# A change to a kernel

A Trainium2 kernel in raw Bass. Each change is traced through the code before it is run; then its result is given, and at the end why.

## The inputs

From the reference program:

~~~python
D_MODEL = 1024
BATCH = 1
SEQ = 512
DEPTH = 2
DEC_BATCH = 8
DEC_SEQ = 4
PAST_LEN = 1024
PAGE_SIZE = 128
HEAD_DIM = 64
R_HEADS = 4
R_WIDTH = R_HEADS * HEAD_DIM
R_DECAY_LORA = 32
R_AAA_LORA = 32
R_GATE_LORA = 64
R_PROJ = 3 * R_WIDTH + R_DECAY_LORA + R_AAA_LORA + R_GATE_LORA
R_SPLITS = [R_WIDTH, 2 * R_WIDTH, 3 * R_WIDTH, 3 * R_WIDTH + R_DECAY_LORA,
            3 * R_WIDTH + R_DECAY_LORA + R_AAA_LORA]
R_GN_EPS = 64e-5
S_Q_HEADS = 8
S_KV_HEADS = 2
S_GROUP = S_Q_HEADS // S_KV_HEADS
S_WIDTH = S_Q_HEADS * HEAD_DIM
S_KV_WIDTH = S_KV_HEADS * HEAD_DIM
S_PROJ = S_WIDTH + 2 * S_KV_WIDTH
WINDOW = 128
ATTN_BLOCK = 128
REL_BUCKETS = 32
REL_MAX_EXACT = 16
REL_MAX_DIST = 128
NEG_INF = -1e30
G_HEADS = 4
G_WIDTH = G_HEADS * HEAD_DIM
G_CONV = 4
G_CHUNK = 64
G_PROJ = 4 * G_WIDTH + 2 * G_HEADS
G_NORM_EPS = 1e-6
MIX_WIDTH = R_WIDTH + S_WIDTH + G_WIDTH
PROJ_DIM = R_PROJ + S_PROJ + G_PROJ
D_FF = 2816
LN_EPS = 1e-5
DN_ALPHA = (2 * DEPTH) ** 0.25
~~~

The reference program's inputs, by name, type and shape:

~~~text
x_prompt: float32 [1, 512, 1024]
x_sample: float32 [8, 4, 1024]
state_rwkv: float32 [2, 8, 4, 64, 64]
state_rwkv_shift: float32 [2, 8, 896]
cache_swa_k: float32 [2, 8, 128, 2, 64]
cache_swa_v: float32 [2, 8, 128, 2, 64]
state_gdn: float32 [2, 8, 4, 64, 64]
state_gdn_conv: float32 [2, 8, 3, 768]
ffn1_w_in: float32 [2, 1024, 5632]
ffn1_w_out: float32 [2, 2816, 1024]
ln1_g: float32 [2, 1024]
ln1_b: float32 [2, 1024]
w_in: float32 [2, 1024, 2696]
rwkv_mu: float32 [2, 896]
rwkv_w0: float32 [2, 256]
rwkv_w_up: float32 [2, 32, 256]
rwkv_a0: float32 [2, 256]
rwkv_a_up: float32 [2, 32, 256]
rwkv_g_up: float32 [2, 64, 256]
rwkv_k_k: float32 [2, 256]
rwkv_k_a: float32 [2, 256]
rwkv_r_k: float32 [2, 4, 64]
rwkv_gn_g: float32 [2, 256]
rwkv_gn_b: float32 [2, 256]
swa_sinks: float32 [2, 8]
rel_table: float32 [32, 8]
gdn_conv_w: float32 [2, 4, 768]
gdn_a_log: float32 [2, 4]
gdn_dt_bias: float32 [2, 4]
gdn_norm_g: float32 [2, 64]
w_out: float32 [2, 1024, 1024]
ln2_g: float32 [2, 1024]
ln2_b: float32 [2, 1024]
ffn2_w_in: float32 [2, 1024, 5632]
ffn2_w_out: float32 [2, 2816, 1024]
ln3_g: float32 [2, 1024]
ln3_b: float32 [2, 1024]
~~~

## The kernel

This version passes the check below. Parts that the changes do not touch are left out, as marked.

~~~python
from contextlib import ExitStack
import numpy as np
import concourse.bass as bass
from concourse import mybir
F32 = mybir.dt.float32
F32R = mybir.dt.float32r
ALU = mybir.AluOpType
ACT = mybir.ActivationFunctionType
AX = mybir.AxisListType
P = 128
D_MODEL, SEQ, DEPTH, DEC_BATCH, DEC_SEQ = 1024, 512, 2, 8, 4
HD = 64
HEADS = 4
R_PROJ, S_PROJ, G_PROJ = 896, 768, 1032
PROJ = R_PROJ + S_PROJ + G_PROJ
D_FF = 2816
# ... lines 17 to 21 left out
KC = D_MODEL // P
FC = D_FF // P
PC = (PROJ + P - 1) // P
LAST_W = PROJ - (PC - 1) * P
# ... lines 26 to 28 left out
N_FFN_IN, N_FFN_OUT = 2 * FC, 3 * KC
BASE_F1I = 0
BASE_F1O = BASE_F1I + N_FFN_IN
BASE_PJ = BASE_F1O + N_FFN_OUT
BASE_WO = BASE_PJ + PC
BASE_F2I = BASE_WO + KC
# ... lines 35 to 57 left out
def constants():
# ... lines 59 to 70 left out
    incl, strict, after = j <= t, j < t, j > t
# ... lines 72 to 90 left out
    for pair in range(2):
        for f in range(P):
            sel[2 * pair + f // HD, pair, f] = 1
# ... lines 94 to 107 left out
M_CST = M_PROJ + PC * NT
# ... lines 109 to 127 left out
M_WORK = 2 * FC * NT
M_FREE = M_WORK + 8 * NT
assert M_FREE + 8 + 6 * P <= ARENA
assert INV_W + 3 * INV_B <= 6 * NT and P <= 8 * 2 * P + 2 * NKEY_S
assert M_TAIL <= M_WORK
START = {"mm_done": 2, "wl_done": 2, "h_done": 2, "z_done": 2, "sq_summed": 2, "z_summed": 1, "xl_done": KC,
         "proj_e": 2, "proj_d": 2}
# ... lines 135 to 141 stand in the diff
    return {e: k + 1 for k, e in enumerate(events)}
INV_PE = in_order([("turned",)]
                  + [e for li in range(1, len(LEVELS)) for e in
                     [("low", li, 0), ("low", li, 1)] + ([("low_s",)] if li == 1 else [("next_s",)] if li == 2 else [])
                     + [(name, li, g) for name in ("t", "v") for g in range(2)]]
                  + [("corner", 0), ("corner", 1), ("side", 0), ("side", 1)])
INV_V = in_order([("start",)]
# ... lines 149 to 153 left out
PER_LAYER.update({"a_in": 2, "a_ln": 8, "a_mm": 2, "a_t": 2, "attn": 5, "attn_h": 5, "attn_l": 5, "attn_out": 32,
# ... lines 155 to 161 left out
                  "lw": 4, "m0_t": 2, "m_next": 16, "neg_max": 5, "newton_end": 8, "par_in": 576, "prep": 4,
# ... lines 163 to 169 left out
def trunk(nc, A, O, layers=DEPTH):
    with ExitStack() as ctx:
# ... lines 172 to 184 left out
        hh = shared.enter_context(nc.sbuf_tensor("hh", [P, FC, NT], F32R))
        hl = shared.enter_context(nc.sbuf_tensor("hl", [P, FC, NT], F32R))
        work = shared.enter_context(nc.sbuf_tensor("work", [P, 8, NT], F32))
        shared.close()
        ar = sb("ar", [P, ARENA])
        s1, s2, nmu, rstd = (work[:, 4 + k, :] for k in range(4))
# ... lines 191 to 195 left out
        def chunk(t, c):
            return t[:, bass.ds(c, 1), 0:NT].rearrange("p a n -> p (a n)")
        LN_SLOT = (0, DEPTH + 1, 2 * DEPTH + 1)
        def affine(k, slot, c):
            return lnp[:, k:k + 1, bass.ds(slot, 1), bass.ds(c, 1)].rearrange("p k a c -> p (k a c)")
        def affine_cols(slot):
            return lnp[:, :, bass.ds(slot, 1), :].rearrange("p k a c -> p (a c) k")
        def col(b, k, n=1):
            return ps[:, b + 1, NH + k:NH + k + n]
        sems, counted = {}, {}
        def sem(name):
            if name not in sems:
                sems[name] = ctx.enter_context(nc.semaphore(name))
            return sems[name]
        def tick(name, by=1):
            counted[name] = counted.get(name, 0) + by
            return sem(name), by
        def at(lay, name, k):
            return lay * PER_LAYER.get(name, 1000) + START.get(name, 0) + k
        def last(lay, name):
            return at(lay, name, counted[name])
        passed = sem("passed")
# ... lines 218 to 225 left out
        w_proj = A["w_in"].rearrange("l (k p) n -> p l k n", p=P)
# ... lines 227 to 229 left out
        proj = ar[:, M_PROJ:M_PROJ + PC * NT].rearrange("p (c n) -> p c n", c=PC)
# ... lines 231 to 313 left out
        def _(sp):
            sp.dma_start(keep[:, :], A["consts"][:, 0:C_KEEP]).then_inc(x_in[0], 16)
            for i in range(TILES):
                sp.dma_start(xin[:, i, :], A["x_prompt"][:, i * P:(i + 1) * P, :].rearrange("b p d -> (b p) d")).then_inc(x_in[min(i, 2)], 16)
            sp.dma_start(xin_s, A["x_sample"].rearrange("b t d -> (b t) d")).then_inc(x_in[2], 16)
            def load(lay, g, u, src):
                sp.wait_ge(sem("wl_done"), at(lay, "wl_done", g + u - 1))
                sp.dma_start(raw[u % 2][:, 0:src.shape[1], 0:src.shape[2]], src).then_inc(raw_in[u % 2], 16)
            def columns(w, lay, blocks, col, width=P):
                return w[:, bass.ds(lay, 1), blocks[0]:blocks[1], bass.ds(col, width)].rearrange("p l k n -> p (l k) n")
            def ffn_weights(lay, n, base):
                with sp.Fori(0, FC) as f:
                    for u, half in enumerate((0, D_FF)):
                        load(lay, base + f * 2, u, columns(w_ffn_in[n], lay, (0, KC), f * P + half))
                with sp.Fori(0, KC // 2) as d:
                    for u in range(6):
                        b0 = sum(G_OUT_BLOCKS[:u % 3])
                        load(lay, base + N_FFN_IN + d * 6, u,
                             columns(w_ffn_out[n], lay, (b0, b0 + G_OUT_BLOCKS[u % 3]), d * (2 * P) + u // 3 * P))
            def one_layer(lay):
                ffn_weights(lay, 0, BASE_F1I)
                for u in range(2):
                    load(lay, BASE_PJ, u, columns(w_proj, lay, (0, KC), u * P))
                sp.wait_ge(sem("mm_done"), at(lay, "mm_done", BASE_PJ))
                sp.sem_inc(passed, 1)
                for u in range(2):
                    load(lay, BASE_PJ + 2, u, columns(w_proj, lay, (0, KC), (2 + u) * P))
# ... lines 341 to 346 stand in the diff
                for h in range(8):
                    get(bias_p[:, h, :], bass.AP(bias_rows.tensor, h * P * ROW + P - 1, [[ROW - 1, P], [1, 2 * P]]))
                get(ar[:, M_BIAS + 8 * 2 * P:M_PAR], bias_samp)
                get(par("sinks"), A["swa_sinks"][bass.ds(lay, 1), :].broadcast_to([P, 8]))
                get(par("sinks_s"), sink_samp[bass.ds(lay, 1), :, :].rearrange("a p j -> (a p) j"))
                get(shift_rows, A["state_rwkv_shift"][bass.ds(lay, 1), :, :].rearrange("a b n -> (a b) n"))
                get(conv_rows, A["state_gdn_conv"][bass.ds(lay, 1), :, :, :].rearrange("a b r n -> (a b r) n"))
# ... lines 354 to 358 left out
                    get(par("lora")[o:o + n, :], A[name][bass.ds(lay, 1), :, :].rearrange("a k n -> (a k) n"))
                for name in ("a0", "k_k", "k_a", "gn_g", "gn_b"):
                    get(par(name), A["rwkv_" + name][bass.ds(lay, 1), :].rearrange("a (c p) -> p (a c)", p=P), True)
                for c in range(2):
                    get(par("r_k")[:, c:c + 1], A["rwkv_r_k"][bass.ds(lay, 1), 2 * c:2 * c + 2, :].rearrange("a h (d x) -> (a h d) x", x=1), True)
                    get(par("norm_g")[64 * c:64 * c + 64, :], A["gdn_norm_g"][bass.ds(lay, 1), :].rearrange("a (d x) -> (a d) x", x=1), True)
                for j in range(4):
# ... lines 366 to 372 stand in the diff
                load(lay, BASE_PJ + PC - 2, 1, columns(w_proj, lay, (0, KC), (PC - 1) * P, LAST_W))
                for u in range(2):
                    load(lay, BASE_WO, u, columns(w_mix, lay, (0, KC), u * P))
                def put(dst, src, name="states_out"):
                    sp.dma_start(dst, src).then_inc(*tick(name, 16))
                def out(name, lay):
# ... lines 379 to 383 left out
                sp.wait_ge(sem("tail_s"), at(lay, "tail_s", 4))
# ... lines 385 to 392 left out
                sp.wait_ge(sem("vt_copied"), at(lay, "vt_copied", 2))
                put(out("p_swa_k", lay).rearrange("a b w j d -> (a b w) (j d)"), ko, "attn_out")
                put(out("p_swa_v", lay).rearrange("a b w j d -> (a b w) (j d)"), vt[:, TILES - 1, :], "attn_out")
                for q in range(4):
                    gd, c = q // 2, q % 2
                    ov = overlays(gd)
                    sp.wait_ge(sem("gram_masked"), at(lay, "gram_masked", 10 * (q + 1)))
                    sp.sem_inc(passed, 1)
                    sp.wait_ge(sem("tok_copied"), at(lay, "tok_copied", 5 * (q + 1)))
                    dst = (ov["s0"] if gd else ov["sl"]).rearrange("p (b n) -> p b n", b=DEC_BATCH)
                    for hp in range(2):
                        src = A["state_gdn" if gd else "state_rwkv"][bass.ds(lay, 1), :, 2 * c + hp, :, :].rearrange("a b m n -> m (a b) n")
                        sp.dma_start(dst[64 * hp:64 * hp + 64], src).then_inc(*tick("state_in", 16))
                    name = "gdn" if gd else "rwkv"
                    if gd:
                        sp.wait_ge(sem("gd_state"), at(lay, "gd_state", c + 1))
                    else:
                        sp.wait_ge(sem("state_ready"), at(lay, "state_ready", 2 * (q + 1)))
# ... lines 411 to 418 left out
                with sp.Fori(1, KC // 2) as c:
                    for u in range(2):
                        load(lay, BASE_WO + c * 2, u, columns(w_mix, lay, (0, KC), c * (2 * P) + u * P))
                ffn_weights(lay, 1, BASE_F2I)
            with sp.Fori(0, layers) as lay:
                one_layer(lay)
            sp.wait_ge(io_low, 2 * TILES + 2)
            sp.dma_start(O["y_prompt"].rearrange("b (i p) d -> p (b i) d", p=P), xin).then_inc(y_out, 16)
            sp.dma_start(O["y_sample"].rearrange("b t d -> (b t) d"), xin_s).then_inc(y_out, 16)
            sp.wait_ge(y_out, 32)
            sp.wait_ge(sem("states_out"), layers * PER_LAYER.get("states_out", 0))
            sp.wait_ge(sem("attn_out"), layers * PER_LAYER.get("attn_out", 0))
            sp.wait_ge(sem("state_out"), layers * PER_LAYER.get("state_out", 0))
        @block.tensor
        def _(pe):
            pe.sem_inc(sem("mm_done"), START["mm_done"])
# ... lines 435 to 448 left out
            def granule(lay, g, u, nblocks, hi, lo, k0, bank, first, last, split_from=None):
                pe.wait_ge(sem("wl_done"), at(lay, "wl_done", g + u + 1))
                for k in range(nblocks):
                    if split_from is not None:
                        pe.wait_ge(sem("xl_done"), at(lay, "xl_done", split_from + k + 1))
                    for n, (w, a) in enumerate(((wh, hi), (wh, lo), (wl, hi))):
                        for h in range(2):
                            n1 = a.shape[2] if h else NH
                            ins = pe.matmul(ps[:, bank + h, 0:n1 - h * NH], w[u % 2][:, k, :], a[:, k0 + k, h * NH:n1],
                                            start=(first and k == 0 and n == 0), stop=(last and k == nblocks - 1 and n == 2))
                ins.then_inc(sem("mm_done"), 1)
            def ffn(lay, ph, base):
                m = 2 * ph
                pe.wait_ge(sem("h_done"), at(lay, "h_done", ph * FC))
                pe.wait_ge(sem("z_done"), at(lay, "z_done", m * KC - 1))
                pe.sem_inc(passed, 1)
# ... lines 465 to 467 left out
                pe.wait_ge(sem("ln_stat"), at(lay, "ln_stat", 5 * m + 2))
                pe.sem_inc(passed, 1)
                for u in range(2, 4):
                    granule(lay, base, u, KC, xh, xl, 0, 2 * u, True, True)
                with pe.Fori(1, FC // 2) as i:
                    for u in range(2):
                        pe.wait_ge(sem("h_done"), at(lay, "h_done", ph * FC + i * 2 + u - 1))
                        granule(lay, base + i * 4, 2 * u, KC, xh, xl, 0, 4 * u, True, True)
                        granule(lay, base + i * 4, 2 * u + 1, KC, xh, xl, 0, 4 * u + 2, True, True)
                pe.wait_ge(sem("h_done"), at(lay, "h_done", (ph + 1) * FC - 1))
                pe.sem_inc(passed, 1)
                for u in range(6):
                    if u < 3:
                        pe.wait_ge(sem("hl_done"), at(lay, "hl_done", ph * FC + sum(G_OUT_BLOCKS[:u + 1])))
                        pe.sem_inc(passed, 1)
                    granule(lay, base + N_FFN_IN, u, G_OUT_BLOCKS[u % 3], hh, hl, sum(G_OUT_BLOCKS[:u % 3]),
                            2 * (u // 3), u % 3 == 0, u % 3 == 2)
                with pe.Fori(1, KC // 2) as d:
                    for u in range(6):
                        if u % 3 == 0:
                            pe.wait_ge(sem("z_done"), at(lay, "z_done", 2 * ph * KC + d * 2 + u // 3 - 1))
                        granule(lay, base + N_FFN_IN + d * 6, u, G_OUT_BLOCKS[u % 3], hh, hl, sum(G_OUT_BLOCKS[:u % 3]),
                                2 * (u // 3), u % 3 == 0, u % 3 == 2)
            def norm_sums(lay, m):
                pe.wait_ge(sem("z_summed"), at(lay, "z_summed", m * KC))
                pe.wait_ge(sem("sq_summed"), at(lay, "sq_summed", m * KC))
                pe.sem_inc(passed, 1)
# ... lines 495 to 497 left out
                ins.then_inc(sem("stats"), 1)
            def one_layer(lay):
                ffn(lay, 0, BASE_F1I)
                pe.wait_ge(sem("z_done"), at(lay, "z_done", KC - 1))
                pe.sem_inc(passed, 1)
                granule(lay, BASE_PJ, 0, KC, xh, xl, 0, 0, True, True, split_from=0)
                norm_sums(lay, 1)
                granule(lay, BASE_PJ, 1, KC, xh, xl, 0, 2, True, True)
                with pe.Fori(1, PC // 2) as c:
                    for u in range(2):
                        pe.wait_ge(sem("proj_e"), at(lay, "proj_e", c * 2 + u - 1))
                        granule(lay, BASE_PJ + c * 2, u, KC, xh, xl, 0, 2 * u, True, True)
                pe.wait_ge(sem("proj_d"), at(lay, "proj_d", PC))
                def mm(dst, lhsT, rhs, start=True, stop=True, **kw):
                    return pe.matmul(dst, lhsT, rhs, start=start, stop=stop, **kw)
                pe.wait_ge(sem("par_in"), at(lay, "par_in", PER_LAYER["par_in"]))
                pe.sem_inc(passed, 1)
# ... lines 515 to 519 left out
                for n, ch in enumerate(tails):
# ... lines 521 to 587 left out
                def token_major(q, srcs):
                    for n, i in enumerate(range(5)):
# ... lines 590 to 597 left out
                def prep_rwkv(q):
# ... lines 599 to 602 left out
                    if q:
                        pe.wait_ge(sem("head_l"), at(lay, "head_l", q))
                        pe.sem_inc(passed, 1)
# ... lines 606 to 628 left out
                def prep_gdn(q):
# ... lines 630 to 632 left out
                    pe.sem_inc(passed, 1)
# ... lines 634 to 661 left out
                def grams(q, gd):
                    lhs = (K_,) if gd else (BT, KT_)
                    for m in range(2 * TILES + 2):
# ... lines 665 to 671 left out
                        else:
                            pe.wait_ge(sem("gram_masked"), at(lay, "gram_masked", 10 * q + m - 3))
                            pe.sem_inc(passed, 1)
                        pr = slice(64 * hp, 64 * hp + 64)
                        for n, a in enumerate(lhs):
                            ins = mm(ps[0:w, bank, 2 * n * w:2 * (n + 1) * w], U[pr, a, o:o + w], U[pr, 0:2, o:o + w])
                        ins.then_inc(*tick("gram"))
                def inverse(q):
                    def v_done(*e):
                        pe.wait_ge(sem("inv_v"), at(lay, "inv_v", q * N_INV_V + INV_V[e]))
                        pe.sem_inc(passed, 1)
                    def a_done(*e):
                        pe.wait_ge(sem("inv_a"), at(lay, "inv_a", q * N_INV_A + INV_A[e]))
                        pe.sem_inc(passed, 1)
# ... lines 686 to 732 left out
                def recurrence(q, gd):
# ... lines 734 to 739 left out
                    for i in range(TILES):
# ... lines 741 to 762 left out
                        if i >= 2:
                            pe.wait_ge(sem("cy_copied"), at(lay, "cy_copied", 4 * q + i - 1))
                            pe.sem_inc(passed, 1)
# ... lines 766 to 774 left out
                def samples(q, gd):
# ... lines 776 to 780 left out
                    pe.sem_inc(passed, 1)
                    if not gd:
# ... lines 783 to 787 left out
                        pe.sem_inc(passed, 1)
# ... lines 789 to 794 left out
                    pe.sem_inc(passed, 1)
                    pe.wait_ge(sem("cx_copied"), at(lay, "cx_copied", 4 * q + 4))
                    pe.sem_inc(passed, 1)
# ... lines 798 to 804 left out
                    pe.sem_inc(passed, 1)
# ... lines 806 to 809 left out
                    pe.sem_inc(passed, 1)
                    pe.wait_ge(sem("cy_copied"), at(lay, "cy_copied", 4 * q + 4))
                    pe.sem_inc(passed, 1)
# ... lines 813 to 823 left out
                    pe.sem_inc(passed, 1)
# ... lines 825 to 837 left out
                    if not gd:
                        pe.wait_ge(sem("m_next"), at(lay, "m_next", 4 * (q + 1)))
                        pe.sem_inc(passed, 1)
# ... lines 841 to 857 left out
                pe.wait_ge(sem("head_l"), at(lay, "head_l", 4))
                pe.sem_inc(passed, 1)
                with pe.Fori(0, KC // 2) as c:
                    for u in range(2):
                        pe.wait_ge(sem("z_done"), at(lay, "z_done", KC + c * 2 + u - 1))
                        granule(lay, BASE_WO + c * 2, u, KC, xh, xl, 0, 2 * u, True, True)
                ffn(lay, 1, BASE_F2I)
# ... lines 865 to 871 stand in the diff
                ins.then_inc(io_tr, 1)
            pe.wait_ge(io_low, TILES + 2)
            for c in range(KC):
                ins = pe.transpose(ps[0:NSAMP, c // 4, c % 4 * P:(c % 4 + 1) * P], x[:, c, SEQ:NT], ident)
            ins.then_inc(io_tr, 1)
        @block.scalar
        def _(act):
            act.sem_inc(sem("proj_d"), START["proj_d"])
# ... lines 880 to 898 left out
            def split(lay, g, u):
                n = g + u
                act.wait_ge(raw_in[u % 2], lay * (NG // 2 * 16) + g * 8 + (u // 2) * 16 + 16)
                act.wait_ge(sem("mm_done"), at(lay, "mm_done", n - 1))
                act.activation(wh[u % 2][:, :, :], raw[u % 2][:, :, :], ACT.Copy).then_inc(sem("wh_done"), 1)
            def stats(lay, m):
                act.wait_ge(sem("ln_stat"), at(lay, "ln_stat", 5 * m + 1))
                act.activation(s1, nmu, ACT.Square).then_inc(sem("ln_root"), 1)
                act.wait_ge(sem("ln_stat"), at(lay, "ln_stat", 5 * m + 2))
# ... lines 908 to 918 stand in the diff
                    split(lay, base + i * 4, 2 * u + 2)
                    act.wait_ge(sem("mm_done"), at(lay, "mm_done", g + 1))
                    act.activation(cols[:, u, 0:2], col(4 * u, 0, 2), ACT.Copy)
                    act.activation(cols[:, u, 4:5], col(4 * u, 1), ACT.Copy, scale=0.25).then_inc(sem("col_sc"), 1)
                    if first:
                        stats(lay, 2 * ph)
                    act.wait_ge(sem("gate_n"), at(lay, "gate_n", f))
                    act.activation(work[:, u, :], work[:, u, :], ACT.Identity, bias=cols[:, u, 4:5]).then_inc(sem("gate_b"), 1)
                    act.wait_ge(sem("gate_b"), at(lay, "gate_b", f))
                    act.activation(work[:, 2 + u, :], work[:, u, :], ACT.Tanh, scale=2.0).then_inc(sem("tanh_done"), 1)
                    split(lay, base + i * 4, 2 * u + 3)
                    act.wait_ge(sem("mm_done"), at(lay, "mm_done", g + 2))
                    act.activation(cols[:, u, 2:4], col(4 * u + 2, 0, 2), ACT.Copy).then_inc(sem("col_sc"), 1)
                    act.wait_ge(sem("h_done"), at(lay, "h_done", f))
# ... lines 933 to 943 stand in the diff
                def out_pair(d, tail):
                    for u in range(6):
                        if not (tail and u >= 4):
                            split(lay, base + N_FFN_IN + d * 6, u + 2)
                        if u % 3 == 2:
                            squares(lay, 2 * ph, d * 2, u // 3)
                            z_high(lay, 2 * ph, lay + (LN_SLOT[1] if ph == 0 else 1), d * 2 + u // 3)
                with act.Fori(0, KC // 2 - 1) as d:
                    out_pair(d, False)
                out_pair(KC // 2 - 1, last)
            def g_cols(lay, n, slot):
                act.wait_ge(sem("lnp_in"), 16 * LN_DMAS)
                act.activation(xh[:, :, NT:NX], affine_cols(slot), ACT.Copy).then_inc(sem("cols_h"), 1)
            def squares(lay, n, c, u):
                act.wait_ge(sem("z_done"), at(lay, "z_done", n * KC + c + u + 1))
                act.wait_ge(sem("sq_summed"), at(lay, "sq_summed", n * KC + c + u - 1))
                act.activation(work[:, 2 + u, :], chunk(x, c + u), ACT.Square).then_inc(sem("sq_done"), 1)
            def z_high(lay, n, slot, c):
                act.activation(chunk(xh, c), chunk(x, c), ACT.Copy, scale=affine(0, slot, c)).then_inc(sem("xh_done"), 1)
            def one_layer(lay):
                split(lay, BASE_F1I, 0)
                split(lay, BASE_F1I, 1)
                ffn(lay, 0, BASE_F1I)
                def proj_chunk(c, u, first=False):
                    g = c * 2 + u + 1
                    split(lay, BASE_PJ + c * 2, u + 2)
                    act.wait_ge(sem("mm_done"), at(lay, "mm_done", BASE_PJ + g))
                    act.activation(cols[:, u, 0:2], col(2 * u, 0, 2), ACT.Copy).then_inc(sem("proj_c"), 1)
                    if first:
                        stats(lay, 1)
                    act.wait_ge(sem("proj_n"), at(lay, "proj_n", g))
# ... lines 975 to 985 stand in the diff
                    return act.activation(dst, src, fn, **kw)
                def rsqrt(dst, src):
                    go(dst, src, ACT.Ln).then_inc(*tick("a_ln"))
                    act.wait_ge(sem("a_ln"), last(lay, "a_ln"))
                    go(dst, dst, ACT.Exp, scale=-0.5).then_inc(*tick("rs_exp"))
                act.wait_ge(sem("rows_t"), at(lay, "rows_t", 1))
                go(xe[:, :, :, 0:3], ps[:, 7, 0:144].rearrange("p (c b r) -> p c b r", c=6, b=DEC_BATCH)).then_inc(*tick("rows_s"))
                go(par("shift"), ps[:, 7, 144:200]).then_inc(*tick("rows_s"))
                act.wait_ge(sem("proj_d"), at(lay, "proj_d", PC))
# ... lines 995 to 1005 left out
                for n in range(TILES):
                    k0 = 0 if n else P
                    act.wait_ge(sem("neg_max"), at(lay, "neg_max", n + 1))
                    for h in range(8):
                        go(att[:, h, k0:], att[:, h, k0:], ACT.Exp, bias=nmx[:, h:h + 1], accum_out=den[:, h:h + 1])
# ... lines 1011 to 1018 left out
                for j in range(2):
                    go(att_s[:, j, :], att_s[:, j, :], ACT.Exp, bias=nmx[:, j:j + 1], accum_out=den[:, j:j + 1])
# ... lines 1021 to 1062 left out
                def prep_gdn(q):
                    c = q - 2
                    for n, a in enumerate((Q_, K_, BV)):
# ... lines 1066 to 1152 left out
                    if q:
                        act.wait_ge(sem("state_out"), at(lay, "state_out", 64 * q))
                    (prep_rwkv if q < 2 else prep_gdn)(q)
                    inverse(q)
                    recurrence(q, q >= 2)
                    samples(q, q >= 2)
                    head_norm(q, q >= 2)
# ... lines 1160 to 1179 stand in the diff
            act.wait_ge(io_tr, 2 * TILES + 3)
            act.activation(xin_s, ps[0:NSAMP, 0:2, :].rearrange("p a n -> p (a n)"), ACT.Copy).then_inc(io_low, 1)
        @block.vector
        def _(dve):
            dve.sem_inc(sem("wl_done"), START["wl_done"])
            dve.sem_inc(sem("h_done"), START["h_done"])
            dve.sem_inc(sem("z_done"), START["z_done"])
            dve.sem_inc(sem("proj_e"), START["proj_e"])
# ... lines 1188 to 1199 left out
            def split(lay, g, u):
                dve.wait_ge(sem("wh_done"), at(lay, "wh_done", g + u + 1))
                dve.wait_ge(sem("mm_done"), at(lay, "mm_done", g + u - 1))
                dve.tensor_tensor(wl[u % 2][:, :, :], raw[u % 2][:, :, :], wh[u % 2][:, :, :].bitcast(F32),
                                  ALU.subtract).then_inc(sem("wl_done"), 1)
            def stats(lay, m):
                dve.wait_ge(sem("stats"), at(lay, "stats", m + 1))
                dve.tensor_scalar(halves(nmu), bank2(4), -1.0, None, ALU.mult).then_inc(sem("ln_stat"), 1)
                dve.wait_ge(sem("ln_root"), at(lay, "ln_root", 3 * m + 1))
                dve.scalar_tensor_tensor(out=halves(rstd), in0=bank2(6), scalar=LN_EPS, in1=halves(s1), op0=ALU.add,
                                         op1=ALU.subtract).then_inc(sem("ln_stat"), 1)
            def newton_ln(lay, m):
                y, t = s2, s1
                dve.wait_ge(sem("ln_root"), at(lay, "ln_root", 3 * m + 3))
                dve.wait_ge(sem("ln_stat"), at(lay, "ln_stat", 5 * m + 2))
                dve.tensor_tensor(t, rstd, y, ALU.mult).then_inc(sem("ln_stat"), 1)
                dve.wait_ge(sem("ln_stat"), at(lay, "ln_stat", 5 * m + 3))
                dve.scalar_tensor_tensor(out=t, in0=t, scalar=-0.5, in1=y, op0=ALU.mult, op1=ALU.mult).then_inc(sem("ln_stat"), 1)
# ... lines 1218 to 1231 stand in the diff
                    if first:
                        stats(lay, 2 * ph)
                        dve.wait_ge(sem("ln_stat"), at(lay, "ln_stat", 5 * 2 * ph + 1))
                    dve.scalar_tensor_tensor(out=halves(work[:, u, :]), in0=halves(nmu), scalar=cols[:, u, 0:1], in1=bank2(4 * u),
                                             op0=ALU.mult, op1=ALU.add).then_inc(sem("ffn_steps"), 1)
                    if first:
                        newton_ln(lay, 2 * ph)
                    dve.wait_ge(sem("ffn_steps"), at(lay, "ffn_steps", 4 * f - 3))
                    dve.scalar_tensor_tensor(out=work[:, u, :], in0=work[:, u, :], scalar=0.25, in1=rstd,
                                             op0=ALU.mult, op1=ALU.mult).then_inc(sem("gate_n"), 1)
                    split(lay, base + i * 4, 2 * u + 3)
                    up = work[:, 4 + u, :]
                    dve.wait_ge(sem("col_sc"), at(lay, "col_sc", 2 * f))
                    dve.scalar_tensor_tensor(out=halves(up), in0=halves(nmu), scalar=cols[:, u, 2:3], in1=bank2(4 * u + 2),
                                             op0=ALU.mult, op1=ALU.add).then_inc(sem("ffn_steps"), 1)
                    dve.wait_ge(sem("tanh_done"), at(lay, "tanh_done", f))
                    dve.scalar_tensor_tensor(out=work[:, u, :], in0=work[:, 2 + u, :], scalar=1.0, in1=work[:, u, :],
                                             op0=ALU.add, op1=ALU.mult).then_inc(sem("ffn_steps"), 1)
                    dve.wait_ge(sem("ffn_steps"), at(lay, "ffn_steps", 4 * f - 2))
                    dve.tensor_tensor(up, up, rstd, ALU.mult).then_inc(sem("ffn_steps"), 1)
                    dve.wait_ge(sem("ffn_steps"), at(lay, "ffn_steps", 4 * f - 1))
# ... lines 1253 to 1258 stand in the diff
                for u in range(2):
# ... lines 1260 to 1267 stand in the diff
                g_cols(lay, 2 * ph, lay + (LN_SLOT[1] if ph == 0 else 1))
                def out_pair(d, tail):
                    for u in range(6):
                        if not (tail and u >= 4):
                            split(lay, base + N_FFN_IN + d * 6, u + 2)
                        if u % 3 == 2:
                            residual(lay, 2 * ph, d * 2, u // 3, base + N_FFN_IN + d * 6 + u + 1, 2 * ph)
                            z_low(lay, 2 * ph, lay + (LN_SLOT[1] if ph == 0 else 1), d * 2 + u // 3)
                with dve.Fori(0, KC // 2 - 1) as d:
                    out_pair(d, False)
                out_pair(KC // 2 - 1, last)
            def g_cols(lay, n, slot):
                dve.wait_ge(sem("cols_h"), at(lay, "cols_h", n + 1))
# ... lines 1281 to 1287 stand in the diff
                dve.wait_ge(sem("xh_done"), at(lay, "xh_done", n * KC + c + 1))
                dve.scalar_tensor_tensor(out=chunk(xl, c), in0=chunk(x, c), scalar=affine(0, slot, c), in1=chunk(xh, c).bitcast(F32),
                                         op0=ALU.mult, op1=ALU.subtract).then_inc(sem("xl_done"), 1)
            def one_layer(lay):
                split(lay, BASE_F1I, 0)
                split(lay, BASE_F1I, 1)
                ffn(lay, 0, BASE_F1I)
                def proj_chunk(c, u, first=False):
                    g = c * 2 + u + 1
                    split(lay, BASE_PJ + c * 2, u + 2)
                    dve.wait_ge(sem("proj_c"), at(lay, "proj_c", g))
                    if first:
                        stats(lay, 1)
                        dve.wait_ge(sem("ln_stat"), at(lay, "ln_stat", 5 + 1))
                    dve.scalar_tensor_tensor(out=halves(work[:, u, :]), in0=halves(nmu), scalar=cols[:, u, 0:1], in1=bank2(2 * u),
                                             op0=ALU.mult, op1=ALU.add).then_inc(sem("proj_e"), 1)
                    if first:
                        newton_ln(lay, 1)
                    dve.wait_ge(sem("proj_e"), at(lay, "proj_e", g))
                    dve.wait_ge(sem("proj_d"), at(lay, "proj_d", g - 2))
                    dve.tensor_tensor(work[:, 2 + u, :], work[:, u, :], rstd, ALU.mult).then_inc(sem("proj_n"), 1)
                for u in range(2):
                    proj_chunk(0, u, u == 0)
# ... lines 1311 to 1317 stand in the diff
                def tt(out, a, b, op):
                    return dve.tensor_tensor(out, a, b, op)
                def ts(out, a, x1, x2, o1, o2):
                    return dve.tensor_scalar(out, a, x1, None, o1) if o2 is None else dve.tensor_scalar(out, a, x1, x2, o1, o2)
                def stt(out, a, x, b, o1, o2):
                    return dve.scalar_tensor_tensor(out=out, in0=a, scalar=x, in1=b, op0=o1, op1=o2)
                def newton(y, v, t):
                    dve.wait_ge(sem("rs_exp"), at(lay, "rs_exp", counted.get("newton_end", 0) + 1))
# ... lines 1326 to 1473 left out
                def prep_gdn(q):
# ... lines 1475 to 1478 left out
                    for s in range(4):
                        for j, a in enumerate(parts):
# ... lines 1481 to 1491 left out
                    for n, a in enumerate(parts):
# ... lines 1493 to 1645 left out
                    tt(xl[:, ch, 0:NT], y, xh[:, ch, 0:NT].bitcast(F32), ALU.subtract).then_inc(*tick("head_l"))
                for q in range(4):
                    if q:
                        dve.wait_ge(sem("state_out"), at(lay, "state_out", 64 * q))
                    (prep_rwkv if q < 2 else prep_gdn)(q)
                    grams(q, q >= 2)
                    inverse(q)
# ... lines 1653 to 1672 stand in the diff
            pool.wait_ge(sem("tab_zero"), 1)
            pool.dma_start(tab[0:32, :], A["rel_table"]).then_inc(sem("tab_in"), 16)
            pool.dma_start(onehot, A["consts"][0:33, C_MIX:C_ALL]).then_inc(sem("tab_in"), 16)
            pool.memset(lnp[:, 0, 0, :], 1.0).then_inc(sem("ln_first"), 1)
            pool.memset(lnp[:, 1, 0, :], 0.0).then_inc(sem("ln_first"), 1)
            pool.memset(s1, 0.0).then_inc(sem("z_summed"), START["z_summed"])
            pool.memset(s2, (1.0 - LN_EPS) * KC).then_inc(sem("sq_summed"), START["sq_summed"])
            def after_granules(n):
                pool.wait_ge(sem("mm_done"), START["mm_done"] + n)
            for n, (slot, k) in enumerate(((slot, k) for slot in (1, 2, 3) for k in range(2))):
                after_granules(2 + n)
                first = (1, LN_SLOT[1], LN_SLOT[2])[slot % 3]
                pool.dma_start(lnp[:, k, first:first + DEPTH, :].rearrange("p l c -> p (l c)"),
                               A[f"ln{slot}_{'gb'[k]}"].rearrange("l (c p) -> p (l c)", p=P),
# ... lines 1687 to 1703 left out
            def sums(lay, n):
                if n != 1:
                    pool.wait_ge(sem("h_done"), at(lay, "h_done", (n // 2 + 1) * FC))
                    pool.sem_inc(passed, 1)
                pool.memset(s1, 0.0).then_inc(*tick("sums_zero"))
                pool.memset(s2, 0.0).then_inc(*tick("sums_zero"))
                pool.wait_ge(sem("sums_zero"), at(lay, "sums_zero", 2 * n + 2))
                pool.sem_inc(passed, 1)
                with pool.Fori(0, KC // 2) as d:
                    for u in range(2):
                        pool.wait_ge(sem("z_done"), at(lay, "z_done", n * KC + d * 2 + u + 1))
                        pool.wait_ge(sem("z_summed"), at(lay, "z_summed", n * KC + d * 2 + u))
                        pool.tensor_tensor(s1, s1, chunk(x, d * 2 + u), ALU.add).then_inc(sem("z_summed"), 1)
                        pool.wait_ge(sem("sq_done"), at(lay, "sq_done", n * KC + d * 2 + u + 1))
                        pool.wait_ge(sem("sq_summed"), at(lay, "sq_summed", n * KC + d * 2 + u))
                        pool.tensor_tensor(s2, s2, work[:, 2 + u, :], ALU.add).then_inc(sem("sq_summed"), 1)
            def one_layer(lay):
                sums(lay, 0)
                pool.wait_ge(sem("proj_d"), at(lay, "proj_d", PC))
                pool.sem_inc(passed, 1)
                pool.memset(qm, 0.0).then_inc(*tick("qm_zero"))
                pool.wait_ge(sem("head_l"), at(lay, "head_l", 4))
                pool.sem_inc(passed, 1)
                pool.wait_ge(sem("state_out"), at(lay, "state_out", 64 * 4))
                pool.sem_inc(passed, 1)
                sums(lay, 1)
                sums(lay, 2)
            with pool.Fori(0, layers) as lay:
                one_layer(lay)
        assert all(PER_LAYER[name] == n for name, n in counted.items())
# ... lines 1734 to 1759 left out
~~~

## The check

Each version is built for the chip and then run in the instruction-level simulator with its race detector on. The run must end, and the outputs must be finite and agree with the reference within bounds. A version can fail by a data race, a semaphore race, a deadlock, NaN or inf, wrong values, a read of memory that it has not written, or a refusal by the build. The simulator fills memory that was never written with NaN and refuses most reads of bytes that still belong to an earlier tile. The race detector takes semaphore waits and drains, with what follows from them, as order. Queue order serves between TensorE's matmuls and transposes, except in the row-tile case below; on another engine it does not order a compute instruction's write after an earlier compute instruction's read, whatever the distance. It also counts as data races, when nothing orders them, two engines on one PSUM bank and 32-partition quadrant, reads included; two matmuls from different row tiles of one tiling mode into one bank and quadrant; and two Pool instructions in which different Q7 cores both read or both write the same 16 partitions, the cores being counted from each operand's start partition. A wait on an engine's compute instruction covers its earlier compute instructions. Most reads of SBUF or PSUM bytes last written under another tensor's name are refused, padding included.

## Change 1, to the kernel above

~~~diff
--- before.py
+++ after.py
@@ -135,7 +135,7 @@
 PER_LAYER = {"wh_done": NG, "wl_done": NG, "mm_done": NG, "col_sc": 4 * FC, "ffn_steps": 8 * FC, "gate_n": 2 * FC, "gate_b": 2 * FC,
              "tanh_done": 2 * FC, "h_done": 2 * FC,
              "hh_done": 2 * FC, "hl_done": 2 * FC, "z_done": 3 * KC, "sq_done": 3 * KC,
-             "z_summed": 3 * KC, "sq_summed": 3 * KC, "sums_zero": 6, "stats": 3, "ln_stat": 15, "ln_root": 9,"cols_h": 3, "re_sub": 3 * KC, "re_mul": 3 * KC, "re_aff": 3 * KC,
+             "z_summed": 3 * KC, "sq_summed": 3 * KC, "sums_zero": 6, "stats": 3, "ln_stat": 15, "ln_root": 9,"cols_h": 3, "fresh": 9 * KC,
              "xh_done": 3 * KC, "xl_done": 3 * KC, "proj_c": PC, "proj_e": PC, "proj_n": PC, "proj_d": PC}
 LN_DMAS = 6
 def in_order(events):
@@ -341,6 +341,9 @@
                 sp.wait_ge(sem("bias_out"), 16 * (8 + 16 * DEPTH + 16))
                 def get(dst, src, slow=False):
                     sp.dma_start(dst, src, allow_slow_non_contiguous=slow).then_inc(*tick("par_in", 16))
+                    for u, n in enumerate((16, 34)):
+                        if counted["par_in"] == 16 * n:
+                            load(lay, BASE_PJ + 4, u, columns(w_proj, lay, (0, KC), (4 + u) * P))
                 def row(name, lay):
                     return A[name][bass.ds(lay, 1), :].rearrange("a n -> (a n)")
                 get(ar[:, M_CST:M_CST + C_MIX - C_KEEP], A["consts"][:, C_KEEP:C_MIX])
@@ -366,7 +369,7 @@
                     get(par("conv_w")[:, j * 6:j * 6 + 6], A["gdn_conv_w"][bass.ds(lay, 1), j, :].rearrange("a (c p) -> p (a c)", p=P), True)
                 get(par("a_log"), A["gdn_a_log"][bass.ds(lay, 1), :].broadcast_to([P, 4]))
                 get(par("dt_bias"), A["gdn_dt_bias"][bass.ds(lay, 1), :].broadcast_to([P, 4]))
-                with sp.Fori(2, PC // 2 - 1) as c:
+                with sp.Fori(3, PC // 2 - 1) as c:
                     for u in range(2):
                         load(lay, BASE_PJ + c * 2, u, columns(w_proj, lay, (0, KC), c * (2 * P) + u * P))
                 load(lay, BASE_PJ + PC - 2, 0, columns(w_proj, lay, (0, KC), (PC - 2) * P))
@@ -865,7 +868,7 @@
             with pe.Fori(0, layers) as lay:
                 one_layer(lay)
             norm_sums(layers, 0)
-            pe.wait_ge(sem("re_aff"), at(layers, "re_aff", KC))
+            pe.wait_ge(sem("fresh"), at(layers, "fresh", 3 * KC))
             for i in range(TILES):
                 for c in range(KC):
                     ins = pe.transpose(ps[:, 2 * i + c // 4, c % 4 * P:(c % 4 + 1) * P], x[:, c, i * P:(i + 1) * P], ident)
@@ -908,11 +911,7 @@
                 act.activation(s2, rstd, ACT.Ln).then_inc(sem("ln_root"), 1)
                 act.wait_ge(sem("ln_root"), at(lay, "ln_root", 3 * m + 2))
                 act.activation(s2, s2, ACT.Exp, scale=-0.5).then_inc(sem("ln_root"), 1)
-            def refresh(lay, m, slot, c):
-                act.wait_ge(sem("re_mul"), at(lay, "re_mul", m * KC + c + 1))
-                act.activation(chunk(x, c), chunk(x, c), ACT.Identity, bias=affine(1, slot, c)).then_inc(sem("re_aff"), 1)
             def ffn(lay, ph, base, last=False):
-                slot = lay + LN_SLOT[2 * ph]
                 def pair(i, u, first=False):
                     f = ph * FC + i * 2 + u + 1
                     g = base + i * 4 + 2 * u
@@ -933,11 +932,7 @@
                     act.activation(chunk(hh, i * 2 + u), work[:, 2 + u, :], ACT.Copy).then_inc(sem("hh_done"), 1)
                 for u in range(2):
                     pair(0, u, u == 0)
-                with act.Fori(1, KC + 1) as i:
-                    for u in range(2):
-                        pair(i, u)
-                    refresh(lay, 2 * ph, slot, i - 1)
-                with act.Fori(KC + 1, FC // 2) as i:
+                with act.Fori(1, FC // 2) as i:
                     for u in range(2):
                         pair(i, u)
                 g_cols(lay, 2 * ph, lay + (LN_SLOT[1] if ph == 0 else 1))
@@ -975,11 +970,7 @@
                     act.activation(chunk(proj, c * 2 + u), work[:, 2 + u, :], ACT.Identity, bias=cols[:, u, 1:2]).then_inc(sem("proj_d"), 1)
                 for u in range(2):
                     proj_chunk(0, u, u == 0)
-                with act.Fori(1, KC + 1) as c:
-                    for u in range(2):
-                        proj_chunk(c, u)
-                    refresh(lay, 1, lay + LN_SLOT[1], c - 1)
-                with act.Fori(KC + 1, PC // 2) as c:
+                with act.Fori(1, PC // 2) as c:
                     for u in range(2):
                         proj_chunk(c, u)
                 def go(dst, src, fn=ACT.Copy, **kw):
@@ -1160,20 +1151,25 @@
                 act.wait_ge(sem("state_out"), at(lay, "state_out", 64 * 4))
                 act.wait_ge(sem("states_out"), at(lay, "states_out", PER_LAYER.get("states_out", 0)))
                 act.wait_ge(sem("head_l"), at(lay, "head_l", 4))
-                with act.Fori(0, KC // 2) as c:
+                with act.Fori(0, KC // 2 - 1) as c:
                     for u in range(2):
                         split(lay, BASE_WO + c * 2, u + 2)
                         squares(lay, 1, c * 2, u)
+                split(lay, BASE_WO + KC - 2, 2)
+                squares(lay, 1, KC - 2, 0)
                 act.wait_ge(sem("mm_done"), at(lay, "mm_done", BASE_F2I))
+                act.sem_inc(passed, 1)
                 g_cols(lay, 1, lay + LN_SLOT[2])
-                for c in range(KC):
+                for c in range(KC - 1):
                     z_high(lay, 1, lay + LN_SLOT[2], c)
+                    if c == 2:
+                        squares(lay, 1, KC - 2, 1)
+                z_high(lay, 1, lay + LN_SLOT[2], KC - 1)
+                split(lay, BASE_WO + KC - 2, 3)
                 ffn(lay, 1, BASE_F2I, True)
             with act.Fori(0, layers) as lay:
                 one_layer(lay)
             stats(layers, 0)
-            for c in range(KC):
-                refresh(layers, 0, layers, c)
             for i in range(TILES):
                 act.wait_ge(io_tr, TILES + 3 + i)
                 act.activation(xin[:, i, :], ps[:, 2 * i:2 * i + 2, :].rearrange("p a n -> p (a n)"), ACT.Copy).then_inc(io_low, 1)
@@ -1218,14 +1214,20 @@
                 dve.wait_ge(sem("ln_stat"), at(lay, "ln_stat", 5 * m + 4))
                 dve.scalar_tensor_tensor(out=rstd, in0=t, scalar=1.5, in1=y, op0=ALU.add, op1=ALU.mult).then_inc(sem("ln_stat"), 1)
                 dve.wait_ge(sem("ln_stat"), at(lay, "ln_stat", 5 * m + 5))
-            def refresh(lay, m, slot, c):
-                dve.tensor_tensor(chunk(x, c), chunk(x, c), nmu, ALU.add).then_inc(sem("re_sub"), 1)
-                dve.wait_ge(sem("re_sub"), at(lay, "re_sub", m * KC + c + 1))
-                dve.scalar_tensor_tensor(out=chunk(x, c), in0=chunk(x, c), scalar=affine(0, slot, c), in1=rstd,
-                                         op0=ALU.mult, op1=ALU.mult).then_inc(sem("re_mul"), 1)
+            def refresh(lay, m, slot, c, step):
+                k = 3 * (m * KC + c) + step
+                if step:
+                    dve.wait_ge(sem("fresh"), at(lay, "fresh", k))
+                if step == 0:
+                    dve.tensor_tensor(chunk(x, c), chunk(x, c), nmu, ALU.add).then_inc(sem("fresh"), 1)
+                elif step == 1:
+                    dve.scalar_tensor_tensor(out=chunk(x, c), in0=chunk(x, c), scalar=affine(0, slot, c), in1=rstd,
+                                             op0=ALU.mult, op1=ALU.mult).then_inc(sem("fresh"), 1)
+                else:
+                    dve.tensor_scalar(chunk(x, c), chunk(x, c), affine(1, slot, c), None, ALU.add).then_inc(sem("fresh"), 1)
             def ffn(lay, ph, base, last=False):
                 slot = lay + LN_SLOT[2 * ph]
-                def pair(i, u, first=False):
+                def pair(i, u, first=False, fresh=None):
                     f = ph * FC + i * 2 + u + 1
                     split(lay, base + i * 4, 2 * u + 2)
                     dve.wait_ge(sem("col_sc"), at(lay, "col_sc", 2 * f - 1))
@@ -1253,6 +1255,9 @@
                     dve.wait_ge(sem("ffn_steps"), at(lay, "ffn_steps", 4 * f - 0))
                     dve.scalar_tensor_tensor(out=work[:, 2 + u, :], in0=up, scalar=cols[:, u, 3:4], in1=work[:, u, :],
                                              op0=ALU.add, op1=ALU.mult).then_inc(sem("h_done"), 1)
+                    if fresh is not None:
+                        for step in ((0,) if u == 0 else (1, 2)):
+                            refresh(lay, 2 * ph, slot, fresh, step)
                     dve.wait_ge(sem("hh_done"), at(lay, "hh_done", f))
                     dve.tensor_tensor(chunk(hl, i * 2 + u), work[:, 2 + u, :], chunk(hh, i * 2 + u).bitcast(F32),
                                       ALU.subtract).then_inc(sem("hl_done"), 1)
@@ -1260,8 +1265,7 @@
                     pair(0, u, u == 0)
                 with dve.Fori(1, KC + 1) as i:
                     for u in range(2):
-                        pair(i, u)
-                    refresh(lay, 2 * ph, slot, i - 1)
+                        pair(i, u, fresh=i - 1)
                 with dve.Fori(KC + 1, FC // 2) as i:
                     for u in range(2):
                         pair(i, u)
@@ -1281,7 +1285,7 @@
                 dve.tensor_tensor(xl[:, :, NT:NX], affine_cols(slot), xh[:, :, NT:NX].bitcast(F32), ALU.subtract)
             def residual(lay, n, c, u, g, m):
                 dve.wait_ge(sem("mm_done"), at(lay, "mm_done", g))
-                dve.wait_ge(sem("re_aff"), at(lay, "re_aff", m * KC + c + u + 1))
+                dve.wait_ge(sem("fresh"), at(lay, "fresh", 3 * (m * KC + c + u + 1)))
                 dve.scalar_tensor_tensor(out=halves(chunk(x, c + u)), in0=halves(chunk(x, c + u)), scalar=ALPHA, in1=bank2(2 * u),
                                          op0=ALU.mult, op1=ALU.add).then_inc(sem("z_done"), 1)
             def z_low(lay, n, slot, c):
@@ -1311,7 +1315,8 @@
                 with dve.Fori(1, KC + 1) as c:
                     for u in range(2):
                         proj_chunk(c, u)
-                    refresh(lay, 1, lay + LN_SLOT[1], c - 1)
+                    for step in range(3):
+                        refresh(lay, 1, lay + LN_SLOT[1], c - 1, step)
                 with dve.Fori(KC + 1, PC // 2) as c:
                     for u in range(2):
                         proj_chunk(c, u)
@@ -1653,20 +1658,25 @@
                     recurrence(q, q >= 2)
                     samples(q, q >= 2)
                     head_norm(q, q >= 2)
-                with dve.Fori(0, KC // 2) as c:
+                with dve.Fori(0, KC // 2 - 1) as c:
                     for u in range(2):
                         split(lay, BASE_WO + c * 2, u + 2)
                         residual(lay, 1, c * 2, u, BASE_WO + c * 2 + u + 1, 1)
+                split(lay, BASE_WO + KC - 2, 2)
+                for u in range(2):
+                    residual(lay, 1, KC - 2, u, BASE_WO + KC - 2 + u + 1, 1)
                 g_cols(lay, 1, lay + LN_SLOT[2])
                 for c in range(KC):
                     z_low(lay, 1, lay + LN_SLOT[2], c)
+                split(lay, BASE_WO + KC - 2, 3)
                 ffn(lay, 1, BASE_F2I, True)
             with dve.Fori(0, layers) as lay:
                 one_layer(lay)
             stats(layers, 0)
             newton_ln(layers, 0)
-            for c in range(KC):
-                refresh(layers, 0, layers, c)
+            for step in range(3):
+                for c in range(KC):
+                    refresh(layers, 0, layers, c, step)
         @block.gpsimd
         def _(pool):
             pool.memset(tab, -1e30).then_inc(sem("tab_zero"), 1)
~~~

### Trace

1. The hunks, in diff order:
   - `PER_LAYER`: drops `re_sub`, `re_mul`, `re_aff`; adds `"fresh": 9 * KC` = 72.
   - SP `get`: at the 16th and 34th `par_in` copy, loads granules BASE_PJ+4 and +5 into `raw[0]` and `raw[1]`.
   - SP loop: `Fori(2, ...)` becomes `Fori(3, ...)`.
   - PE tail: waits `fresh` at 3*KC of index `layers`.
   - ACT: `refresh` removed; the FFN and projection loops merged.
   - ACT mix-out: last trip peeled, `squares` of chunk 7 placed after the third `z_high`, the split of BASE_F2I+1 placed after all `z_high`; final refresh removed.
   - DVE `refresh`: three steps on `x`, all counted by `fresh`, bias now `tensor_scalar`.
   - DVE `pair`: step 0 in u=0, steps 1 and 2 in u=1; `residual` waits `fresh`; the projection loop runs three steps per trip.
   - DVE mix-out: last trip peeled likewise; the final refresh becomes step-major.

2. Loads. PC = 22, so the old loop covered c = 2..9, the new one c = 3..9, chunks 6..19; chunks 20 and 21 follow by themselves. `par_in` is 576 = 36 copies, so 16 and 34 are both reached before the loop. Does loading early overwrite a raw buffer in use? The load of BASE_PJ+4 waits `wl_done` for BASE_PJ+3 splits, so granule +2, the former tenant of `raw[0]`, is split. The load of +5 waits for granule +3. DVE makes those splits in `proj_chunk(0, 0)` and `proj_chunk(0, 1)`, which need no `par_in`. PE waits for `par_in` only after `proj_d` reaches PC. No cycle, and each `raw_in` semaphore still has one load in flight. Closed.

3. Count of `fresh` in one layer: FFN 0 has i = 1..8, one step in u=0 and two in u=1, so 24; the projection has c = 1..8 with three each, 24; FFN 1 has 24. Sum 72 = 9*KC. The base for index `layers` is 72*layers.

4. Loop trips. For FFN 0, i=1: step 0 takes the count 0 to 1; step 1 has k=1 and waits for 1, then makes 2; step 2 has k=2, waits for 2, makes 3. i=4, chunk 3: the count is 9, step 1 waits for 10 after step 0 made 10. i=8, chunk 7: count 21, step 1 waits 22, step 2 waits 23, end 24. The projection with m=1 starts at 24 and its k starts at 24. Chunk-major order agrees with k.

5. Is moving step 0 into u=0 a write of `x` against an earlier read? Pool's sums and ACT's squares end in `z_summed` and `sq_summed`, on which PE waits in `norm_sums`; `stats` then reaches DVE. ACT's `z_high` is covered by `xh_done` in DVE's low part. For the projection, DVE's own `xl` read is covered through `xl_done`, PE's granule, `mm_done`, `proj_c`. For the FFN the PE lines 465 to 467 are left out. Both steps read `nmu` or `rstd` after `newton_ln`'s last wait. No unordered access shows.

6. New operand: `dve.tensor_scalar(chunk(x, c), chunk(x, c), affine(1, slot, c), None, ALU.add)`. A [P,1] scalar in SBUF is legal for VectorE by the Trainium skill's page on VectorE. Who wrote it? For slot 0, `pool.memset(lnp[:, 1, 0, :], 0.0)` precedes the memset of `s1` that starts `z_summed`, on which PE waits before `stats`. For later slots ACT's `g_cols` waits for all of `lnp_in` and `cols_h` carries that to DVE. Closed.

7. `residual` waits `3 * (m*KC + c + u + 1)`. The first needs 3, the last 24 above the m base; both are reached before the out loop. That wait also orders the last reads of `nmu` before the next `stats` write.

8. Mix-out. ACT loop c = 0..2 splits WO granules 2..7; the peeled `split(..., 2)` is BASE_WO+8 = BASE_F2I, and `split(..., 3)` is BASE_F2I+1. DVE has the same order. `z_high` overwrites `xh` only after `mm_done` covers BASE_F2I granules, all WO ones. Is `z_high(7)` ahead of z? `squares(lay, 1, KC - 2, 1)` waits `z_done` for chunk 7 and runs at c == 2, earlier. Can chunk 7's late square stall the ring? It needs `mm_done`, `z_done` and `sq_summed` of chunk 5, none of which needs BASE_F2I+1. DVE's residuals no longer sit behind that split. No cycle.

9. The final refresh on DVE, outside the loop:
   `for step in range(3): for c in range(KC): refresh(layers, 0, layers, c, step)`, with `k = 3 * (m * KC + c) + step` and m = 0. Does this numbering fit step-major order? Relative to 72*layers:
   - step 0, c = 0..7: no waits, eight increments, count 8.
   - step 1, c=0: waits 1, count 9 after.
   - c=1: waits 4, has 9, then 10.
   - c=2: waits 7, has 10, then 11.
   - c=3: waits 10, has 11, then 12.
   - c=4: waits 13, has 12.

   The wait is `dve.wait_ge(sem("fresh"), at(layers, "fresh", k))`. Every printed increment of `fresh` is on DVE, inside `refresh`, and the next one stands behind this wait.

10. Could an offset help? `START` has no `fresh`, so `START.get` gives 0, and `at` gives layers*72 + 13 against a final 72*layers + 12 from step 3's count. Only one increment is missing, but none can come. PE waits for relative 24 at `pe.wait_ge(sem("fresh"), at(layers, "fresh", 3 * KC))`; ACT then waits on `io_tr`, SP on `io_low`. All stay blocked.

11. Ranking. The wait at step 1, chunk 4 of the last refresh can never be met, on any schedule. The printed lines show no race or wrong value in the layers before it. The forecast is a hang after both layers have run, before `y_prompt` is written.

Verdict before the run: it deadlocks (chance of passing: 2 in 100).

### Result

The version deadlocked.

~~~text
DeadlockException: Deadlock detected!
simulate(): machine quiescent with 57 timeline(s) still parked — deadlock:
  core 0 I-11606: parked on SemWait { wait: SyncWait { sync_type: semaphore, id: 205, ant_name: Some("fresh"), wait_mode: sem_ge_imm, wait_value: Some(157), wait_reg: None }, receive_overhead_ns: 7 }
  core 0 I-11966: parked on SemWait { wait: SyncWait { sync_type: semaphore, id: 96, ant_name: Some("barrier_Pool_Activation_PE_DVE_SP_gather"), wait_mode: sem_ge_imm, wait_value: Some(4), wait_reg: None }, receive_overhead_ns: 8 }
[cut]
~~~

## Trying a fix

Step 9 of the trace already found this fault. The parked wait is on `fresh` for 157, which is 2*72 + 13: step 1 of chunk 4, when the step-major loop has counted only 12. The barrier line is another timeline's; the rest is cut.

~~~diff
--- before.py
+++ after.py
@@ -1215,6 +1215,7 @@
                 dve.scalar_tensor_tensor(out=rstd, in0=t, scalar=1.5, in1=y, op0=ALU.add, op1=ALU.mult).then_inc(sem("ln_stat"), 1)
                 dve.wait_ge(sem("ln_stat"), at(lay, "ln_stat", 5 * m + 5))
-            def refresh(lay, m, slot, c, step):
-                k = 3 * (m * KC + c) + step
+            def refresh(lay, m, slot, c, step, k=None):
+                if k is None:
+                    k = 3 * (m * KC + c) + step
                 if step:
                     dve.wait_ge(sem("fresh"), at(lay, "fresh", k))
@@ -1677,5 +1678,5 @@
             for step in range(3):
                 for c in range(KC):
-                    refresh(layers, 0, layers, c, step)
+                    refresh(layers, 0, layers, c, step, (step - 1) * KC + c + 1)
         @block.gpsimd
         def _(pool):
~~~

Step 1 of chunk c now waits for c + 1 and step 2 for KC + c + 1, exactly the preceding step's own increment, and the final count stays 24 for PE. Later increments already issued are not counted by these waits, but they follow the counted ones on DVE, as with `ffn_steps` at 4 * f - 2. The layer loops keep their numbering. The remaining risk is a race in the earlier hunks that the deadlock hid. Chance of passing: 88 in 100.

The patched version passed the check.

The run confirms that the step-major last refresh ends once its waits count in its own order; the patched version was not run on a chip. The patch cures the fault: every wait in that nest names the increment its chunk needs, and the total stays 24. It gives up no part of the change and adds no order beyond those increments. The other printed calls run chunk by chunk and need no mending. No run tested the early loads or the peeled trips alone.

## Why change 1 failed

The deciding rule is code arithmetic: a threshold must be reachable by increments not queued behind it. Before the change, `re_sub`, `re_mul` and `re_aff` each counted one increment per chunk, and the wait on `re_sub` stood directly behind its own increment. A chip would hang too (not run); the Trainium skill's page on debugging hangs names unsatisfiable semaphore waits as a usual cause.

The trace in hindsight. The forecast was right, by the real cause. Steps 3, 9 and 10 decided it, and they hold: the layer total, the count against the wait in the last nest, and the absence of an offset in `START`.

Step 5 rested partly on left-out lines, as it said. The patched version keeps the early loads, the three-step refresh, the peeled output trips and the step-major last nest, so its pass bears out steps 2, 4, 5 and 8 and the thresholds in step 7 together for the checker, along with the legality of the `tensor_scalar` in step 6.

The last sentence of step 7 is false. The pairs i = 9 and 10 and the projection trips c = 9 and 10 still read `nmu` after the phase's 24th increment of `fresh`, so the wait in `residual` covers only the reads in `refresh` and those before them. The later reads are ordered by DVE's own waits on `ffn_steps` at 4 * f - 2 and on `proj_e` at g.

To carry over. When several steps share one semaphore and each wait is computed from an index formula, check every call site's loop order against that formula. A nest swapped at one site can outrun it for a few trips and then wait for its own later increment.
